# A change to a kernel

A Trainium2 kernel in Tile. Each change is traced through the code before it is run; then its result is given, and at the end why.

## The inputs

From the reference program:

~~~python
D_MODEL = 1024
BATCH = 1
SEQ = 512
DEPTH = 1
D_HEAD = 64
NSA_HEADS = 8
NSA_KV_HEADS = 2
NSA_GROUP = NSA_HEADS // NSA_KV_HEADS
D_NSA = NSA_HEADS * D_HEAD
D_KV = NSA_KV_HEADS * D_HEAD
N_BRANCH = 3
N_GATES = NSA_HEADS * N_BRANCH
CMP_BLOCK = 32
CMP_STRIDE = 16
CMP_HIDDEN = 256
SEL_BLOCK = 64
SEL_TOPK = 16
WINDOW = 512
Q_BLOCK = 64
GMLP_GROUPS = 8
GMLP_GROUP_DIM = 64
D_GMLP = GMLP_GROUPS * GMLP_GROUP_DIM
CHUNK = 128
D_MIX = D_NSA + D_GMLP
D_PROJ = D_NSA + 6 * D_KV + N_GATES + 2 * D_GMLP
SPLITS = (D_NSA, D_NSA + D_KV, D_NSA + 2 * D_KV, D_NSA + 3 * D_KV, D_NSA + 4 * D_KV, D_NSA + 5 * D_KV, D_NSA + 6 * D_KV, D_NSA + 6 * D_KV + N_GATES)
REL_BUCKETS = 32
REL_MAX_DIST = 128
D_FF = 2816
CONV_WIDTH = 3
EPS = 1e-6
NEG_INF = -1e30
FORCED_SCORE = 1e4
_first_inputs = first_inputs
_narrow_inputs = first_inputs
DEPTH_2 = 2
CHUNK_2 = 64
Q_BLOCK_2 = 128
ROPE_THETA = 10000.0
RMS_EPS = 1e-6
A_HEADS = D_MODEL // 128
A_HEAD_DIM = 64
IDX_HEADS = 8
def setup_inputs(seed=0):
    out = dict(first_inputs(seed))
    for name, value in second_inputs(seed + 1).items():
        if name != "x":
            out[name + "_2"] = value
    for name, value in third_inputs(seed + 2).items():
        if name != "x":
            out[name + "_3"] = value
    return out
def setup_inputs(seed=0):
    import zlib
    import numpy as np
    out = dict(_drawn_inputs(seed))
    spreads = {}
    factors = {'cmp_b1_k': 3.767, 'k_norm_cmp': 2.838}
    for name, (base, spread) in spreads.items():
        noise = np.random.default_rng([zlib.crc32(name.encode()), seed]).standard_normal(out[name].shape)
        drawn = base * np.exp(spread * noise) if base else spread * noise
        out[name] = jnp.asarray(drawn.astype(out[name].dtype))
    for name, factor in factors.items():
        out[name] = (out[name] * factor).astype(out[name].dtype)
    return out
~~~

## The kernel

This version passes the check below. Parts that the changes do not touch are left out, as marked.

~~~python
import math
from collections import deque
from contextlib import ExitStack
from functools import partial
import numpy as np
import concourse.bacc as bacc
import concourse.bass as bass
import concourse.tile as tile
from concourse import mybir
from concourse.bass_utils import run_bass_kernel_spmd
F32 = mybir.dt.float32
F32R = mybir.dt.float32r
# ... lines 13 to 17 left out
P = 128
T = 512
KT = 8
NT = 4
# ... lines 22 to 49 left out
def prep(i):
# ... lines 51 to 72 left out
    kc, vc, ks, vs, kw, vw = (w[:, 512 + 128 * j : 640 + 128 * j] for j in range(6))
# ... lines 74 to 99 left out
    for s in "kv":
        d.add("pe" + s, np.tile(i["cmp_pe_" + s][0].T, (2, 1)))
# ... lines 102 to 109 left out
    sb = np.repeat(i["sgu_b"][0].reshape(4, 2, 1, P), 64, axis=2).transpose(1, 2, 0, 3).reshape(P, 512)
    a["b1_sgub"] = np.ascontiguousarray(sb)
    a["b1_c"], a["b1_d"], a["b1_e"] = c.array(), d.array(), e.array()
    for l in range(2):
        w = i["w_in_2"][l]
        qa, ka, va, iq, ik, iw, qb, kb, vb = np.split(w, np.cumsum([512, 512, 512, 256, 32, 8, 512, 512])[:8], axis=1)
        n = f"b2{l}_"
        a[n + "win"] = kpieces(np.concatenate([iq, ik, ik, ik, ik, qa, ka, qb, kb], 1))
        a[n + "wtA"] = kmajor(np.concatenate([iw, va[:, :256]], 1))
        a[n + "wtB"] = kmajor(va[:, 256:])
        a[n + "wtC"] = np.concatenate([kmajor(vb[:, :256]), kmajor(vb[:, 256:])], 1)
        a[n + "wout"] = kpieces(i["w_out_2"][l])
# ... lines 122 to 134 left out
    for dim in (64, 32):
        inv = np.float32(10000.0) ** (-np.arange(0, dim, 2, dtype=np.float32) / np.float32(dim))
        ang = (np.arange(T, dtype=np.float32)[:, None] * inv[None, :]).T
# ... lines 138 to 140 left out
    cm = np.zeros((P, T), np.float32)
# ... lines 142 to 144 left out
    z, xbc, dt, qkv, gz, ga, gb, gs, gg = np.split(
# ... lines 146 to 168 left out
class Build:
    def __init__(self, tc, aps, offs, ctx):
        self.tc, self.nc, self.aps, self.offs = tc, tc.nc, aps, offs
        self.ctx = ctx
# ... lines 173 to 179 stand in the diff
    def t(self, shape, tag=None, bufs=None, dt=F32, name="t"):
        nm = self.n(name)
        return self.sb.tile(shape, dt, name=nm, tag=tag or nm, bufs=bufs or 1)
    def make_slots(self, n):
        self.slots = deque(range(n))
        self.rings = {}
        self.owned = {}
    def t512(self, dt=F32, name="t"):
        k = self.slots.popleft()
        v = self.t([P, T], tag=f"slot{k}", dt=dt, name=name)
        self.owned[id(v)] = (v, k)
        return v
    def free(self, *items):
        for it in items:
            if isinstance(it, (list, tuple)):
                self.free(*it)
            elif it is not None:
                self.slots.append(self.owned.pop(id(it))[1])
    def tmp(self, dt=F32, name="tmp"):
        return self.t([P, T], tag="tmp", bufs=self.TMP, dt=dt, name=name)
    def set_ring(self, **kinds):
        for kind, n in kinds.items():
            self.slots.extend(self.rings.pop(kind, ()))
            if n:
                self.rings[kind] = deque(self.slots.popleft() for _ in range(n))
    def r512(self, kind, dt=F32):
        ring = self.rings[kind]
        ring.rotate(-1)
        return self.t([P, T], tag=f"slot{ring[-1]}", dt=dt, name=kind)
    def small(self, n, dt=F32, name="sm"):
        return self.t([P, n], tag=f"small{n}", bufs=8 if n <= 8 else 2, dt=dt, name=name)
    def banks(self, **kinds):
        self.bank = {k: deque(v) for k, v in kinds.items()}
    def pst(self, kind="mm", name="p"):
        ring = self.bank[kind]
        ring.rotate(-1)
        return self.ps.tile([P, T], F32, name=self.n(name), tag=f"bank{ring[-1]}", bufs=1)
# ... lines 217 to 220 left out
    def load_pack(self, name, shared=None):
        ap = self.aps[name]
        if shared is not None:
            shared.append(self.t512(name="pack"))
# ... lines 225 to 229 left out
    def load_piece(self, ap):
        nc = self.nc
        n = ap.shape[1]
        raw = self.t([P, 1024], tag="wraw", bufs=self.WR, name="wraw")[:, :n]
        nc.sync.dma_start(raw, ap)
        hi, lo = (self.t([P, 1024], tag=tg, bufs=self.WS, dt=F32R, name=tg)[:, :n] for tg in ("whi", "wlo"))
        nc.scalar.copy(hi, raw)
        nc.vector.tensor_tensor(lo, raw, hi.bitcast(F32), op=ALU.subtract)
        return hi, lo
    def split(self, src, name="s", tiles=None):
        hi = self.t512(F32R, name + "h") if tiles is None else tiles[0]
        lo = self.t512(F32R, name + "l") if tiles is None else tiles[1]
        self.nc.scalar.copy(hi, src)
# ... lines 243 to 279 stand in the diff
    def scores(self, q, k, qt, masks, mx, sm):
        nc = self.nc
        n = P * (qt + 1)
        out = [self.pst("s", "s") for _ in range(2)]
# ... lines 284 to 290 stand in the diff
            nc.vector.tensor_tensor_reduce(
                t[:, :n], out[g][:, :n], masks[g], 1.0, 3e38, op0=ALU.add, op1=ALU.min, accum_out=mx[:, g : g + 1]
            )
            nc.scalar.activation(
                t[:, :n], t[:, :n], AF.Exp, bias=mx[:, g : g + 1], scale=-1.0, accum_out=sm[:, g : g + 1]
            )
            tb.append(t)
        return tb
    def turned(self, t, qt):
        nc = self.nc
        n = P * (qt + 1)
# ... lines 302 to 308 stand in the diff
    def rsqrt(self, y, v):
        nc = self.nc
        n = v.shape[-1]
        ti = self.t([P, n], tag=f"rsi{n}", bufs=2, dt=I32, name="rsi")
# ... lines 313 to 315 left out
        for _ in range(3):
            nc.vector.scalar_tensor_tensor(u, v, -0.5, y, op0=ALU.mult, op1=ALU.mult)
            nc.vector.tensor_tensor(u, u, y, op=ALU.mult)
            nc.vector.scalar_tensor_tensor(y, u, 1.5, y, op0=ALU.add, op1=ALU.mult)
# ... lines 320 to 326 stand in the diff
        self.nc.vector.tensor_copy(e, cols.unsqueeze(3).to_broadcast([P, NT, 2, 64]))
        return self.bcast_cols(lambda tt: e[:, tt].rearrange("p h d -> p (h d)"), tag)
    def stat(self, scale=None, ways=1):
        return {"acc": [], "n": 0, "scale": scale, "ways": ways}
    def stat_add(self, st, k, src):
        nc = self.nc
        scale = 1.0 if st["scale"] is None else st["scale"][:, k : k + 1]
        accs, i = st["acc"], st["n"] % st["ways"]
        if len(accs) <= i:
            accs.append(self.t512(name="sqacc"))
            nc.scalar.activation(accs[i], src, AF.Square, scale=scale)
        else:
            sq = self.tmp(name="sq")
            nc.scalar.activation(sq, src, AF.Square, scale=scale)
            eng = nc.vector if i else nc.gpsimd
            eng.tensor_tensor(accs[i], accs[i], sq, op=ALU.add)
        st["n"] += 1
    def col_sums(self, *accs):
# ... lines 345 to 351 stand in the diff
        return ps[:, :NT]
    def stat_end(self, st):
        v = self.small(4)
        self.nc.vector.tensor_scalar(v, self.col_sums(*st["acc"]), 1.0 / 1024, EPS, op0=ALU.mult, op1=ALU.add)
        self.free(st["acc"])
        r = self.t([P, NT], tag="rcol", bufs=4, name="rcol")
        self.rsqrt(r, v)
        return r
    def bcast_row(self, r):
        pb = self.bcast_cols(lambda tt: r[:, tt : tt + 1].to_broadcast([P, P]))
# ... lines 362 to 364 left out
    def norm_in(self, x, g, hi, lo):
        self.nc.scalar.activation(hi, x, AF.Copy, scale=g)
        self.nc.vector.scalar_tensor_tensor(lo, x, g, hi.bitcast(F32), op0=ALU.mult, op1=ALU.subtract)
    def xg_tiles(self):
        return [(self.t512(F32R, "xh"), self.t512(F32R, "xl")) for _ in range(KT)]
    def block1(self, x, B, first, g_next, stats):
        nc, C = self.nc, self.C
        self.banks(mm=(0, 1, 2), at=(3, 4), hd=(5,), rel=(6,), qss=(7,))
        self.set_ring(cmp=4)
        win, wtok, wv = self.aps["b1_win"], self.aps["b1_wtok"], self.aps["b1_wv"]
        st = self.stat(ways=2)
        xg = self.xg_tiles()
        for k in range(KT):
            self.norm_in(x[k], B["g_attn"][:, k : k + 1], *xg[k])
        second = self.load_piece(win[1])
        for k in range(KT):
# ... lines 381 to 384 left out
        rcol = self.stat_end(st)
        rbc = self.bcast_row(rcol)
        def proj(m, piece=None):
            ps = self.lin_T(win[m], xg, piece=piece)
# ... lines 389 to 391 left out
        qk, pss = [], self.pst("qss", "qss")
        def proj_qk(m):
            qk.append(proj(2 + m))
            sq = self.tmp(name="qsq")
            nc.scalar.activation(sq, qk[m], AF.Square)
            for tt in range(NT):
                nc.tensor.matmul(
                    pss[:, tt * 12 + 2 * m : tt * 12 + 2 * m + 2], sq[:, tt * P : (tt + 1) * P], C["blk2"],
                    start=True, stop=True,
                )
        def windows(src, s):
            pe = D["pe" + s]
            j2 = lambda ap: ap.rearrange("p (j n) -> p j n", j=8)
            blk = [j2(self.r512("cmp")) for _ in range(2)]
# ... lines 406 to 414 left out
            return [self.split(b.rearrange("p j n -> p (j n)"), "blk") for b in blk]
        hts = []
        def hidden(blk, s):
            ps = self.pst("hd", "hid")
            w1 = self.aps["b1_cw1" + s]
            for c in range(4):
                w = self.load_piece(w1[:, c * 1024 : (c + 1) * 1024])
                for j in range(4):
                    jj = c * 4 + j
                    b = [p[:, jj % 8 * 64 : jj % 8 * 64 + 64] for p in blk[jj // 8]]
                    self.mm3(ps[:64, :256], b, [p[:, j * 256 : (j + 1) * 256] for p in w], jj == 0, jj == 15)
# ... lines 426 to 429 left out
            pt = self.pst("hd", "hT")
            for j in range(2):
                nc.tensor.transpose(pt[:, j * 64 : (j + 1) * 64], h2[:, j * P : (j + 1) * P], C["ident"][:64, :64])
# ... lines 433 to 444 left out
        ps = self.pst("hd", "kcmp")
# ... lines 446 to 451 left out
        ps = self.pst("hd", "kcss")
# ... lines 453 to 458 left out
        ps = self.pst("hd", "kcb")
        nc.tensor.matmul(ps[:, :64], rk[:64].to_broadcast([64, P]), C["ident"][:64, :64], start=True, stop=True)
# ... lines 461 to 527 left out
        qs, ks = [], []
# ... lines 529 to 535 left out
        self.banks(mm=(0, 1, 2), at=(3, 4), hd=(5,), rel=(6, 7))
        for qt in range(NT):
            nv = 8 * qt + 7
            for g in range(2):
                ps = self.pst("rel", "sc")
                hs, ts, ns = slice(64 * g, 64 * g + 64), slice(qt * P, (qt + 1) * P), slice(32 * g, 32 * g + nv + 1)
# ... lines 542 to 547 left out
                mx = self.small(4)
# ... lines 549 to 554 left out
                sm = self.small(4)
                for r in range(4):
                    nc.scalar.activation(
                        pc[:, r, :nv], pc[:, r, :nv], AF.Exp, bias=mx[:, r : r + 1], scale=-1.0,
                        accum_out=sm[:, r : r + 1],
# ... lines 560 to 568 left out
                pt = self.pst("hd", "pcT")
                nc.tensor.transpose(pt[:, :P], pc.rearrange("p r n -> p (r n)"), C["ident"])
# ... lines 571 to 573 left out
        ss, g2 = self.small(4), []
# ... lines 575 to 587 left out
        for tt in range(NT):
# ... lines 589 to 623 left out
        mix = [None] * KT
        self.banks(mm=(0, 1), s=(2, 3, 4), tr=(5, 6), o=(7,), at=(2, 3, 4))
        self.set_ring(cmp=0, stile=6, pts=6)
        for r in range(4):
            O = self.pst("o", "O")
            for g in range(2):
                nc.tensor.matmul(O[64 * g : 64 * g + 64], vpad[:, g, r], pcT[g], start=True, stop=False)
            for br in range(2):
                for qt in range(NT):
                    N = P * (qt + 1)
                    mx, sm, f = self.small(2), self.small(2), self.small(2)
                    tb = self.scores(
                        qs[r], ks[br], qt, [strip[4 * g + r][:, 384 - P * qt :] for g in range(2)], mx, sm
                    )
                    nc.vector.reciprocal(f, sm)
                    gsel = gate[:, qt].rearrange("p (g r b) -> p g r b", g=2, b=3)[:, :, r, 1 + br]
                    nc.vector.tensor_tensor(f, f, gsel, op=ALU.mult)
                    pts = []
                    for g in range(2):
                        nc.vector.tensor_scalar(tb[g][:, :N], tb[g][:, :N], f[:, g : g + 1], None, op0=ALU.mult)
                        pts.append(self.turned(tb[g], qt))
                    for kt in range(qt + 1):
                        for g in range(2):
                            nc.tensor.matmul(
                                O[64 * g : 64 * g + 64, qt * P : N],
                                vtok[kt][:, br * P + 64 * g : br * P + 64 * g + 64], pts[g][:, kt * P : (kt + 1) * P],
                                start=False, stop=br == 1 and qt == 3 and kt == 3,
                            )
            self.free(qs[r], strip[r], strip[4 + r])
            mix[r] = self.split(O, "o")
# ... lines 654 to 657 left out
            else:
                ms = ((0, 1, 2), (3, 4, 5), (6, 7))[r - 1]
                self.out_proj(x, self.aps["b1_wout"][:, :, 512:], mix[4:], None, [], ms)
        self.free(ks, pcT, vtk, vps, mix[4:])
        self.set_ring(stile=0, pts=0)
        mix = mix[:4]
        st = self.stat()
        hg = self.out_proj(x, self.aps["b1_wout"][:, :, :512], mix, B["g_ffn"], [st])
        self.free(mix)
# ... lines 667 to 669 left out
        def ff(f):
            cv = []
            for h in range(2):
# ... lines 673 to 676 left out
                o = self.tmp(name="cv")
                nc.scalar.activation(
                    o, up, AF.Identity, scale=cw(2), bias=B["conv_b"][:, 2 * f + h : 2 * f + h + 1]
                )
                for j in (1, 2):
                    late = o[:, j:]
                    nc.vector.scalar_tensor_tensor(late, up[:, : T - j], cw(2 - j), late, op0=ALU.mult, op1=ALU.add)
                cv.append(o)
            nc.scalar.activation(cv[1], cv[1], AF.Silu)
            nc.vector.tensor_tensor(cv[0], cv[0], cv[1], op=ALU.mult)
            return self.split(cv[0], "act")
# ... lines 688 to 690 left out
    def rope(self, ps, dim, cs, sn):
        nc = self.nc
        o, t = (self.r512("rope") for _ in range(2))
        nc.scalar.copy(o, ps)
        for p in range(0, P, dim):
            for a, b in ((p, p + dim // 2), (p + dim // 2, p)):
                nc.scalar.dma_start(t[a : a + dim // 2], o[b : b + dim // 2])
        nc.gpsimd.tensor_tensor(o, o, cs, op=ALU.mult)
        nc.vector.tensor_tensor(t, t, sn, op=ALU.mult)
        nc.gpsimd.tensor_tensor(o, o, t, op=ALU.add)
        return o
# ... lines 702 to 708 stand in the diff
        rbc = self.bcast_row(rcol)
        def table(name):
            t = self.t512(name="tab")
            nc.sync.dma_start(t, self.aps[name])
            nc.vector.tensor_tensor(t, t, rbc, op=ALU.mult)
            return t
# ... lines 715 to 722 stand in the diff
            nc.vector.tensor_scalar(
# ... lines 724 to 731 stand in the diff
            nc.vector.match_replace(sc, m8, sc, -3e38)
        for qt in range(1, NT):
            N = P * (qt + 1)
            sc = self.t512(name="isc")
            msl.append(sc)
# ... lines 737 to 743 stand in the diff
                else:
                    r = self.tmp(name="relu")
                    nc.scalar.activation(r[:, :N], ps[:, :N], AF.Relu)
                    nc.vector.scalar_tensor_tensor(sc[:, :N], r[:, :N], w, sc[:, :N], op0=ALU.mult, op1=ALU.add)
            nc.gpsimd.memset(sc[:64, N - 64 : N], -BIG)
            masks.append(sc[:, :N])
            top += [partial(top8, sc[:, :N]) for _ in range(16)]
            top.append(
# ... lines 752 to 762 stand in the diff
                A["wtC"][:, c * 2048 : (c + 1) * 2048], 256, xg,
                lambda tt, ps: nc.scalar.activation(
                    vB[tt][:, c * 256 : (c + 1) * 256], ps, AF.Copy, scale=rcol[:, tt : tt + 1]
                ),
            )
        lam_init = 0.8 - 0.6 * math.exp(-0.3 * l)
        lp = self.tmp(name="lam")
        nc.sync.dma_start(lp[:, :256], self.aps[f"b2{l}_lam"])
        nc.vector.tensor_tensor(lp[:, :128], lp[:, :128], lp[:, 128:256], op=ALU.mult)
        ls, nlam = self.small(2), self.t([P, 1], tag="nlam", bufs=2, name="nlam")
        nc.vector.tensor_reduce(ls, lp[:, :128].rearrange("p (a d) -> p a d", a=2), axis=AX.X, op=ALU.add)
        le = self.small(2)
        nc.scalar.activation(le, ls, AF.Exp)
# ... lines 776 to 864 stand in the diff
        st2 = self.stat()
        hg = self.out_proj(x, A["wout"][:, :, :512], mix, G[f"g_ffn{l}"], [st2])
        self.free(mix)
        rbc2 = self.bcast_row(self.stat_end(st2))
        return self.ffn(x, lambda f: self.swiglu(A["wup"], f, hg, rbc2), A["wdn"], hg, rbc2, g_next, stats)
    def conv4(self, m, ps, rbc, Q, out):
        nc = self.nc
        up = self.r512("cv")
        nc.vector.tensor_tensor(up, ps, rbc, op=ALU.mult)
        cw = lambda j: Q["cw"][:, 4 * m + j : 4 * m + j + 1]
        nc.scalar.activation(out, up, AF.Copy, scale=cw(3))
        for j in (1, 2, 3):
            late = out[:, j:]
            nc.vector.scalar_tensor_tensor(late, up[:, : T - j], cw(3 - j), late, op0=ALU.mult, op1=ALU.add)
# ... lines 879 to 883 left out
    def block3(self, x, xg, rcol, Q, g_next, stats):
        nc, C = self.nc, self.C
        mm = nc.tensor.matmul
        win = self.aps["b3_win"]
        c4 = lambda ap: ap.rearrange("p (c i) -> p c i", c=NT)
        ts = lambda tt: slice(tt * P, (tt + 1) * P)
        per_head = lambda ap, h: ap[:, :, h].unsqueeze(2).to_broadcast([P, NT, P])
        self.banks(mm=(0, 1), at=(2, 3), kk=(4, 5), ss=(6,), lv=(7,))
        self.set_ring(row=3, cv=3)
        rows = self.tc.dram_tile([56, T], F32, name="rows")
        rbc = self.bcast_row(rcol)
        def spread(r, c0=0):
            t = self.r512("row")
            full = rows[:, :]
            nc.sync.dma_start(t[:, c0:], bass.AP(full.tensor, full.offset + r * T + c0, [[0, P], [1, T - c0]]))
            return t
        def to_rows(cols, n, r0):
            ps = self.pst("at", "rows")
            for tt in range(NT):
                nc.tensor.transpose(ps[:n, ts(tt)], cols[:, tt], C["ident"])
            t = self.tmp(name="rowt")[:n]
            nc.scalar.copy(t, ps[:n])
            nc.sync.dma_start(rows[r0 : r0 + n, :], t)
        ps = self.pst("at")
        wh, wl = self.load_piece(self.aps["b3_wsm"])
        for k in range(KT):
            s = slice(k * 32, (k + 1) * 32)
            self.mm3(ps[:32], (wh[:, s], wl[:, s]), xg[k], k == 0, k == KT - 1)
        raw = self.tmp(name="sv")[:32]
        nc.scalar.copy(raw, ps[:32])
        ps = self.pst("at", "svT")
        for tt in range(NT):
            nc.tensor.transpose(ps[:, tt * 32 : tt * 32 + 32], raw[:, ts(tt)], C["ident"][:32, :32])
        as_cols = lambda t, n: t[:, : NT * n].rearrange("p (t c) -> p t c", t=NT)
        csl = [self.t512(name="cols") for _ in range(2)]
# ... lines 919 to 921 left out
        v, y, zz, z2 = (as_cols(self.tmp(name="sv"), n) for n in (32, 24, 24, 24))
        nc.vector.tensor_tensor(
            v, as_cols(ps, 32), rcol.unsqueeze(2).to_broadcast([P, NT, 32]), op=ALU.mult
        )
        nc.scalar.activation(betac, v[:, :, 24:], AF.Tanh, scale=0.5)
        nc.vector.tensor_scalar(betac, betac, 0.5, 0.5, op0=ALU.mult, op1=ALU.add)
        ea = self.small(24)
        nc.scalar.activation(ea, Q["alog"], AF.Exp)
        v = v[:, :, :24]
        all4 = lambda ap: ap.unsqueeze(1).to_broadcast([P, NT, 24])
        nc.vector.tensor_tensor(v, v, all4(Q["dtb"]), op=ALU.add)
        nc.scalar.activation(y, v, AF.Abs)
        nc.scalar.activation(y, y, AF.Exp, scale=-1.0)
        nc.vector.tensor_scalar(zz, y, 2.0, None, op0=ALU.add)
        nc.vector.reciprocal(zz, zz)
# ... lines 937 to 948 left out
        ps = self.pst("at", "cum")
# ... lines 950 to 956 left out
        ps = self.pst("at", "last")
        mm(cols(ps), C["ident"][:, 127:128].to_broadcast([P, P]), cum2, start=True, stop=True)
        nc.vector.tensor_tensor(eend, cols(ps), cumc, op=ALU.subtract)
# ... lines 960 to 977 left out
        AT, pss = {}, self.pst("ss", "kss")
        for h in range(8):
            k = self.conv4(8 + h, self.lin_T(win[8 + h], xg), rbc, Q, self.t512(name="k"))
            nc.sync.dma_start(dK[h], k)
            sq = self.tmp(name="ksq")
# ... lines 983 to 1043 left out
        def levels(h):
            Th, TTh = half_T[h]
            T3, TT3, A3 = c4(Th), c4(TTh), c4(AT[h])
            xs = self.tmp(name="xlev")
# ... lines 1048 to 1099 left out
        self.banks(mm=(0, 1), at=(2,), tr=(3,), o=(4, 6), yo=(5, 7))
# ... lines 1101 to 1117 left out
        for g in range(2):
            Bg, Cg = BC[g], BC[2 + g]
            xs = xsg[4 * g : 4 * g + 4]
            pt = self.pst("tr", "Bt")
            for tt in range(NT):
                nc.tensor.transpose(pt[:, ts(tt)], Bg[:, ts(tt)], C["ident"])
# ... lines 1124 to 1132 left out
            for tt in range(NT):
                pt = self.pst("tr", "xt")
                for m in range(4):
                    nc.tensor.transpose(pt[:, m * P : (m + 1) * P], xs[m][:, ts(tt)], C["ident"])
# ... lines 1137 to 1195 left out
        self.banks(mm=(0, 1), at=(4,), tr=(2, 3), pv=(5, 6), lv=(5, 6), o=(7,))
# ... lines 1197 to 1205 left out
        def delta(h, q, vt, zt):
            TT3 = c4(TT[h])
            kn, em, ge = self.t512(name="kn"), self.t512(name="em"), spread(40 + h, P)
            nc.sync.dma_start(kn, dK[h])
            nc.sync.dma_start(em, dE[h])
            pt = self.pst("tr", "vt")
            for tt in range(NT):
                nc.tensor.transpose(pt[:, ts(tt)], vt[:, ts(tt)], C["ident"])
            vb, kbe, kd = vt, self.t512(name="kbe"), self.t512(name="kd")
            nc.vector.tensor_tensor(c4(vb), c4(pt), per_head(vbs, h), op=ALU.mult)
            pt = self.pst("tr", "kt")
            for tt in range(NT):
                nc.tensor.transpose(pt[:, ts(tt)], kn[:, ts(tt)], C["ident"])
# ... lines 1219 to 1223 left out
            qk = em
            nc.vector.tensor_tensor(qk, ps, em, op=ALU.mult)
            sq = self.tmp(name="qsq")
# ... lines 1227 to 1235 left out
            O = self.pst("o", "O")
            S, ss = None, self.small(4)
            for tt in range(NT):
# ... lines 1239 to 1246 left out
                if tt < 3:
# ... lines 1248 to 1256 left out
                    S = S2
# ... lines 1258 to 1262 left out
            oT = self.tmp(name="oT")
            nc.vector.tensor_tensor(c4(oT), c4(O), r.unsqueeze(2).to_broadcast([P, NT, P]), op=ALU.mult)
            pt = self.pst("tr", "oT")
            for tt in range(NT):
                nc.tensor.transpose(pt[:, ts(tt)], oT[:, ts(tt)], C["ident"])
# ... lines 1268 to 1277 left out
        for m in range(KT):
# ... lines 1279 to 1285 left out
        for h in range(8):
# ... lines 1287 to 1289 left out
            if h >= 3:
                gates.append(gate(60 + len(gates)))
        while len(gates) < 8:
            gates.append(gate(60 + len(gates)))
        self.set_ring(row=0, cv=0)
        mg = []
        for m in range(KT):
# ... lines 1297 to 1299 left out
            pt = self.tmp(name="part")
            nc.sync.dma_start(pt, dP[m])
            nc.gpsimd.tensor_tensor(t, t, pt, op=ALU.add)
            mg.append(self.scaled(t, 0.5, "mg"))
        self.free(yg, xg, rbc, gates, csl)
        st2 = self.stat()
        hg = self.out_proj(x, self.aps["b3_wout"], mg, Q["g_ffn"], [st2])
# ... lines 1307 to 1311 left out
    def swiglu(self, w, f, hg, rbc):
        nc = self.nc
        pg = self.lin_T(w[2 * f], hg)
        g = self.tmp(name="g")
# ... lines 1316 to 1320 left out
        return self.split(g, "act")
    def ffn(self, x, ff, wdn, hg, rbc, g_next, stats):
        h = FF // 2
        act = [ff(f) for f in range(h)]
        self.out_proj(x, wdn[:, :, : h * P], act, None, [])
# ... lines 1326 to 1328 left out
        r = self.out_proj(x, wdn[:, :, h * P :], act, g_next, stats)
        self.free(act)
        return r
    def out_proj(self, x, w, xs, g, stats, ms=range(KT)):
        nc = self.nc
        hg = []
        for m in ms:
            ps = self.lin_T(w[m], xs)
            nc.vector.tensor_tensor(x[m], x[m], ps, op=ALU.add)
            if g is not None:
                t = (self.t512(F32R, "xh"), self.t512(F32R, "xl"))
                self.norm_in(x[m], g[:, m : m + 1], *t)
                hg.append(t)
            for st in stats:
                self.stat_add(st, m, x[m])
        return hg
    def gelu2(self, x, out):
        nc = self.nc
        nc.scalar.activation(out, x, AF.Square)
        nc.vector.scalar_tensor_tensor(out, out, 1.0 / 0.044715, x, op0=ALU.add, op1=ALU.mult)
# ... lines 1349 to 1357 stand in the diff
        b.TMP, b.WR, b.WS = 4, 4, 3
        b.banks(mm=(0, 1), at=(2, 3, 4), s=(2, 3, 4), tr=(5, 6), o=(7,))
        nc = tc.nc
        b.make_slots(NS)
        x = [b.t([P, T], name=f"x{k}") for k in range(KT)]
        if stage in (1, 3):
            B = b.load_pack("b1_c")
            first = b.load_piece(aps["b1_win"][0])
            for k in range(KT):
                nc.sync.dma_start(x[k], aps["xT"][:, k])
            b.C, G, Q = (b.load_pack(n) for n in ("cst", "b2_c", "b3_c"))
            st = b.stat()
            xg = b.block1(x, B, first, G["g_mix0"], [st])
        else:
            b.C, G, Q = (b.load_pack(n) for n in ("cst", "b2_c", "b3_c"))
            for k in range(KT):
                nc.sync.dma_start(x[k], aps["xT"][:, k])
        if stage == 2:
            st = b.stat()
            xg = b.xg_tiles()
            for k in range(KT):
                b.norm_in(x[k], G["g_mix0"][:, k : k + 1], *xg[k])
                b.stat_add(st, k, x[k])
        if stage in (2, 3):
            st1 = b.stat()
            xg = b.block2(0, x, xg, st, G, G["g_mix1"], [st1])
            st2 = b.stat()
            gfm = b.t([P, KT], name="gfm")
            nc.vector.tensor_tensor(gfm, G["g_final"], Q["g_mix"], op=ALU.mult)
            st3 = b.stat(G["g_final"])
            xg = b.block2(1, x, xg, st1, G, gfm, [st2, st3])
            r1 = b.stat_end(st2)
            v, r2 = b.small(4), b.small(4)
# ... lines 1391 to 1397 left out
            for k in range(KT):
                nc.vector.scalar_tensor_tensor(x[k], x[k], G["g_final"][:, k : k + 1], rbc, op0=ALU.mult, op1=ALU.mult)
            b.free(rbc)
        if stage in (3, 4):
            if stage == 4:
                st = b.stat()
                xg = b.xg_tiles()
                for k in range(KT):
                    b.norm_in(x[k], Q["g_mix"][:, k : k + 1], *xg[k])
# ... lines 1407 to 1409 left out
            b.block3(x, xg, r2, Q, None, [st])
            rbc = b.bcast_row(b.stat_end(st))
            for k in range(KT):
                nc.vector.scalar_tensor_tensor(x[k], x[k], Q["g_out"][:, k : k + 1], rbc, op0=ALU.mult, op1=ALU.mult)
        for k in range(KT):
            nc.sync.dma_start(out[:, k], x[k])
def kernel(**inputs):
    arrays, offs = prep(inputs)
    nc = bacc.Bacc("TRN2", target_bir_lowering=False, num_devices=1)
    aps, feed = {}, {}
    for name, a in arrays.items():
        feed["in_" + name] = a
        aps[name] = nc.dram_tensor("in_" + name, a.shape, mybir.dt.from_np(a.dtype), kind="ExternalInput").ap()
    out = nc.dram_tensor("out_y", (P, KT, T), F32, kind="ExternalOutput").ap()
    with tile.TileContext(nc) as tc:
        build(tc, aps, offs, out)
    r = run_bass_kernel_spmd(nc, [feed], core_ids=[0])
    y = np.asarray(r.results[0]["out_y"])
    return np.ascontiguousarray(y.transpose(2, 1, 0).reshape(1, T, KT * P))
~~~

## The check

Each version is built for the chip and then run in the instruction-level simulator with its race detector on. The run must end, and the outputs must be finite and agree with the reference within bounds. A version can fail by a data race, a semaphore race, a deadlock, NaN or inf, wrong values, a read of memory that it has not written, or a refusal by the build. The simulator fills memory that was never written with NaN and refuses most reads of bytes that still belong to an earlier tile. Tile gives a tile its slot at its first write; tiles of one tag take their slots in the order in which the code first writes them, while other ready work may be reordered; a deadlock over slots is found when the kernel is built.

## Change 1, to the kernel above

~~~diff
--- before.py
+++ after.py
@@ -173,7 +173,13 @@
         self.uid = 0
         self.sb = ctx.enter_context(tc.tile_pool(name="sb", bufs=1))
         self.ps = ctx.enter_context(tc.tile_pool(name="ps", bufs=1, space=PSUM))
-        self.nsplit = 0
+        self.pinned = False
+    def pe(self, ins):
+        return self.tc.keep_in_program_order(ins) if self.pinned else ins
+    def mm(self, *a, **k):
+        self.pe(self.nc.tensor.matmul(*a, **k))
+    def tp(self, *a):
+        self.pe(self.nc.tensor.transpose(*a))
     def n(self, s):
         self.uid += 1
         return f"{s}_{self.uid}"
@@ -243,37 +249,50 @@
         self.nc.vector.tensor_tensor(lo, src, hi.bitcast(F32), op=ALU.subtract)
         return hi, lo
     def lin_T(self, ap, xs, tag="mm", piece=None):
+        return last_of(self.lin_steps(ap, xs, tag, piece))
+    def lin_steps(self, ap, xs, tag="mm", piece=None):
         nk = len(xs)
-        out = self.pst(tag)
+        out = None
         k = 0
         while k < nk:
             c = min(8, nk - k)
             wh, wl = piece or self.load_piece(ap[:, k * P : (k + c) * P])
+            out = out or self.pst(tag)
             for j in range(c):
                 s = slice(j * P, (j + 1) * P)
                 self.mm3(out, (wh[:, s], wl[:, s]), xs[k + j], k + j == 0, k + j == nk - 1)
+                yield out
             k += c
-        return out
-    def lin_tok(self, ap, n, xs, done):
+    def lin_tok(self, *args):
+        last_of(self.tok_steps(*args))
+    def tok_steps(self, ap, n, xs, done, wide=1):
         c = 1024 // n
-        pieces = [self.load_piece(ap[:, k * n : min(k + c, KT) * n]) for k in range(0, KT, c)]
-        mm = self.nc.tensor.matmul
-        for tt in range(NT):
-            ps = self.pst("mm")[:, :n]
-            ts = slice(tt * P, (tt + 1) * P)
-            for k in range(KT):
-                wh, wl = pieces[k // c]
-                s = slice((k % c) * n, (k % c + 1) * n)
-                mm(ps, xs[k][0][:, ts], wh[:, s], start=k == 0, stop=False)
-                mm(ps, xs[k][0][:, ts], wl[:, s], start=False, stop=False)
-                mm(ps, xs[k][1][:, ts], wh[:, s], start=False, stop=k == KT - 1)
-            done(tt, ps)
+        mm = self.mm
+        for t0 in range(0, NT, wide):
+            pss = [self.pst("mm")[:, :n] for _ in range(wide)]
+            for k0 in range(0, KT, c):
+                kn = min(c, KT - k0)
+                if t0 == 0:
+                    pieces = [] if k0 == 0 else pieces
+                    pieces.append(self.load_piece(ap[:, k0 * n : (k0 + kn) * n]))
+                wh, wl = pieces[k0 // c]
+                for tt, ps in enumerate(pss, t0):
+                    ts = slice(tt * P, (tt + 1) * P)
+                    for k in range(k0, k0 + kn):
+                        s = slice((k - k0) * n, (k - k0 + 1) * n)
+                        mm(ps, xs[k][0][:, ts], wh[:, s], start=k == 0, stop=False)
+                        mm(ps, xs[k][0][:, ts], wl[:, s], start=False, stop=False)
+                        mm(ps, xs[k][1][:, ts], wh[:, s], start=False, stop=k == KT - 1)
+                        if k % 2:
+                            yield
+            for tt, ps in enumerate(pss, t0):
+                done(tt, ps)
     def scaled(self, o, scale, name):
         t = self.t512(F32R, name + "h"), self.t512(F32R, name + "l")
         self.norm_in(o, scale, *t)
         return t
     def mm3(self, out, w, x, start=True, stop=True):
-        mm = self.nc.tensor.matmul
+        mm = self.mm
         mm(out, w[0], x[0], start=start, stop=False)
         mm(out, w[0], x[1], start=False, stop=False)
         mm(out, w[1], x[0], start=False, stop=stop)
@@ -284,7 +303,7 @@
         for c, (i, j) in enumerate(((0, 0), (0, 1), (1, 0))):
             for g in range(2):
                 hs = slice(64 * g, 64 * g + 64)
-                nc.tensor.matmul(out[g][:, :n], q[i][hs, qt * P : n], k[j][hs, :n], start=c == 0, stop=c == 2)
+                self.mm(out[g][:, :n], q[i][hs, qt * P : n], k[j][hs, :n], start=c == 0, stop=c == 2)
         tb = []
         for g in range(2):
             t = self.r512("stile")
@@ -302,7 +321,7 @@
         pt = self.pst("tr", "tr")
         for kt in range(qt + 1):
             ks = slice(kt * P, (kt + 1) * P)
-            nc.tensor.transpose(pt[:, ks], t[:, ks], self.C["ident"])
+            self.tp(pt[:, ks], t[:, ks], self.C["ident"])
         o = self.r512("pts")
         nc.scalar.copy(o[:, :n], pt[:, :n])
         return o
@@ -320,7 +339,7 @@
     def bcast_cols(self, col_of_tt, tag="at"):
         ps = self.pst(tag, "bc")
         for tt in range(NT):
-            self.nc.tensor.matmul(ps[:, tt * P : (tt + 1) * P], col_of_tt(tt), self.C["ident"], start=True, stop=True)
+            self.mm(ps[:, tt * P : (tt + 1) * P], col_of_tt(tt), self.C["ident"], start=True, stop=True)
         return ps
     def bcast_pairs(self, cols, tag="at"):
         e = self.tmp(name="bexp").rearrange("p (t h d) -> p t h d", t=NT, h=2)
@@ -345,7 +364,7 @@
         ps = self.pst("at", "ss")
         for tt in range(NT):
             for i, a in enumerate(accs):
-                self.nc.tensor.matmul(
+                self.mm(
                     ps[:, tt : tt + 1], a[:, tt * P : (tt + 1) * P], self.C["ones"],
                     start=i == 0, stop=i == len(accs) - 1,
                 )
@@ -702,7 +721,7 @@
     def block2(self, l, x, xg, st, G, g_next, stats):
         nc, C = self.nc, self.C
         A = {k: self.aps[f"b2{l}_{k}"] for k in ("win", "wtA", "wtB", "wtC", "wout", "wup", "wdn")}
-        self.banks(mm=(0, 1), s=(2, 3, 4), tr=(5,), o=(6, 7), at=(7,))
+        self.banks(mm=(0, 1, 5, 6), s=(2, 3, 4), at=(7,))
         self.set_ring(stile=6, pts=4, rope=4)
         cmask = self.load_t512("b2_cmask")
         rcol = self.stat_end(st)
@@ -715,8 +734,11 @@
         ci, si, cs, sn = (table(n) for n in ("b2_cos32", "b2_sin32", "b2_cos64", "b2_sin64"))
         self.free(rbc)
         rotated = lambda m, dim, c, s: self.rope(self.lin_T(A["win"][m], xg), dim, c, s)
-        idx = [self.split(rotated(m, 32, ci, si), "idx") for m in range(3)]
+        idx = [self.split(rotated(m, 32, ci, si), "idx") for m in (2, 0, 1)]
         self.free(ci, si)
+        heads = lambda q, k: (
+            self.scaled(rotated(q, 64, cs, sn), -0.125, "q"), self.split(rotated(k, 64, cs, sn), "k")
+        )
         vA = [self.t512(name="vA") for _ in range(NT)]
         iw = self.t([P, NT, 8], tag="iw", bufs=2, name="iw")
         def doneA(tt, ps):
@@ -724,8 +746,10 @@
                 iw[:, tt], ps[:, :8], rcol[:, tt : tt + 1], 1.0 / 16, op0=ALU.mult, op1=ALU.mult
             )
             nc.scalar.activation(vA[tt][:, :256], ps[:, 8:264], AF.Copy, scale=rcol[:, tt : tt + 1])
-        self.lin_tok(A["wtA"], 264, xg, doneA)
-        masks, msl, top, last = [cmask[:, 384:]], [], [], [None]
+        self.lin_tok(A["wtA"], 264, xg, doneA, 4)
+        order = [(11, 15), (12, 16), (13, 17), (14, 18), (3, 7), (4, 8), (5, 9), (6, 10)]
+        qk = {0: heads(*order[0])}
+        masks, msl, top = [cmask[:, 384:]], [], []
         def top8(sc):
             m8 = self.t([P, 8], tag="m8", bufs=4, name="m8")
             nc.vector.max(m8, sc)
@@ -737,7 +761,7 @@
             for h in range(8):
                 hs = slice(32 * (h % 4), 32 * (h % 4) + 32)
                 ps = self.pst("s", "is")
-                self.mm3(ps[:, :N], [p[hs, qt * P : N] for p in idx[h // 4]], [p[hs, :N] for p in idx[2]])
+                self.mm3(ps[:, :N], [p[hs, qt * P : N] for p in idx[1 + h // 4]], [p[hs, :N] for p in idx[0]])
                 w = iw[:, qt, h : h + 1]
                 if h == 0:
                     nc.vector.tensor_scalar(sc[:, :N], ps[:, :N], 0.0, w, op0=ALU.max, op1=ALU.mult)
@@ -752,11 +776,7 @@
                 partial(nc.vector.tensor_scalar, sc[:, :N], sc[:, :N], -2e38, BIG, op0=ALU.is_gt, op1=ALU.mult)
             )
         self.free(idx)
-        heads = lambda q, k: (
-            self.scaled(rotated(q, 64, cs, sn), -0.125, "q"), self.split(rotated(k, 64, cs, sn), "k")
-        )
         mix = [None] * KT
-        qk = [heads(11, 15)]
         vB = [self.t512(name="vB") for _ in range(NT)]
         for c in range(2):
             self.lin_tok(
@@ -776,89 +796,131 @@
         nc.vector.scalar_tensor_tensor(nlam, le[:, 1:2], -lam_init, le[:, :1], op0=ALU.add, op1=ALU.subtract)
         gsub = self.t([P, 1], tag="gsub", bufs=2, name="gsub")
         nc.vector.tensor_scalar(gsub, G[f"g_sub{l}"], 1.0 - lam_init, None, op0=ALU.mult)
-        def attend_diff(h, q, k):
-            O = self.pst("o", "O")
-            s0, ss = self.small(4), self.small(4)
-            sq = self.tmp(name="osq")
-            for qt in range(NT):
-                N, ts = P * (qt + 1), slice(qt * P, (qt + 1) * P)
-                mx, sm, f = self.small(2), self.small(2), self.small(1)
-                tb = self.scores(q, k, qt, [cmask[:, T - N :]] * 2, mx, sm)
-                nc.vector.reciprocal(f, sm[:, 1:2])
-                nc.vector.scalar_tensor_tensor(f, f, nlam, sm[:, :1], op0=ALU.mult, op1=ALU.mult)
-                last[0] = nc.vector.scalar_tensor_tensor(
-                    tb[0][:, :N], tb[1][:, :N], f, tb[0][:, :N], op0=ALU.mult, op1=ALU.add
+        self.banks(mm=(0, 1), s=(2, 3, 4), tr=(5,), o=(6, 7), at=(7,))
+        state, tails, at = {}, [], [0]
+        def diff_scores(u, qt):
+            N = P * (qt + 1)
+            if qt == 0:
+                state[u] = self.small(4), self.small(4), self.tmp(name="osq")
+            mx, sm, f = self.small(2), self.small(2), self.small(1)
+            tb = self.scores(*qk[u], qt, [cmask[:, T - N :]] * 2, mx, sm)
+            nc.vector.reciprocal(f, sm[:, 1:2])
+            nc.vector.scalar_tensor_tensor(f, f, nlam, sm[:, :1], op0=ALU.mult, op1=ALU.mult)
+            nc.vector.scalar_tensor_tensor(tb[0][:, :N], tb[1][:, :N], f, tb[0][:, :N], op0=ALU.mult, op1=ALU.add)
+            nc.gpsimd.tensor_copy(state[u][0][:, qt : qt + 1], sm[:, :1])
+            return tb[:1]
+        def diff_values(u, qt, pts):
+            if qt == 0:
+                O[u] = self.pst("o", "O")
+            s0, ss, sq = state[u]
+            ts = slice(qt * P, (qt + 1) * P)
+            for kt in range(qt + 1):
+                self.mm(
+                    O[u][:, ts], pts[0][:, kt * P : (kt + 1) * P], vB[kt][:, u * P : (u + 1) * P],
+                    start=kt == 0, stop=kt == qt,
                 )
-                nc.gpsimd.tensor_copy(s0[:, qt : qt + 1], sm[:, :1])
-                pts = self.turned(tb[0], qt)
-                for kt in range(qt + 1):
-                    nc.tensor.matmul(
-                        O[:, ts], pts[:, kt * P : (kt + 1) * P], vB[kt][:, h * P : (h + 1) * P], start=kt == 0, stop=kt == qt
-                    )
-                nc.scalar.activation(sq[:, ts], O[:, ts], AF.Square, accum_out=ss[:, qt : qt + 1])
-            self.free(q, k)
+            nc.scalar.activation(sq[:, ts], O[u][:, ts], AF.Square, accum_out=ss[:, qt : qt + 1])
+            if qt < 3:
+                return
             v, r = self.small(4), self.small(4)
             nc.vector.scalar_tensor_tensor(v, s0, EPS, s0, op0=ALU.mult, op1=ALU.mult)
             nc.vector.scalar_tensor_tensor(v, ss, 1.0 / 128, v, op0=ALU.mult, op1=ALU.add)
             self.rsqrt(r, v)
             c4 = lambda ap: ap.rearrange("p (c i) -> p c i", c=NT)
             ob = self.tmp(name="ob")
-            nc.vector.tensor_tensor(c4(ob), c4(O), r.unsqueeze(2).to_broadcast([P, NT, P]), op=ALU.mult)
-            pt = self.pst("tr", "oT")
-            for qt in range(NT):
-                ts = slice(qt * P, (qt + 1) * P)
-                nc.tensor.transpose(pt[:, ts], ob[:, ts], C["ident"])
-            mix[4 + h] = self.scaled(pt, gsub, "o")
-        def attend_sparse(m, q, k, O, qts):
-            for qt in qts:
-                N = P * (qt + 1)
-                mx, sm, f = self.small(2), self.small(2), self.small(2)
-                tb = self.scores(q, k, qt, [masks[qt]] * 2, mx, sm)
-                nc.vector.reciprocal(f, sm)
-                pts = []
+            nc.vector.tensor_tensor(c4(ob), c4(O[u]), r.unsqueeze(2).to_broadcast([P, NT, P]), op=ALU.mult)
+            def tail():
+                pt = self.pst("tr", "oT")
+                for qt in range(NT):
+                    ts = slice(qt * P, (qt + 1) * P)
+                    self.tp(pt[:, ts], ob[:, ts], C["ident"])
+                mix[4 + u] = self.scaled(pt, gsub, "o")
+            tails.append((at[0] + TA, tail))
+        def sparse_scores(u, qt):
+            N = P * (qt + 1)
+            mx, sm, f = self.small(2), self.small(2), self.small(2)
+            tb = self.scores(*qk[u], qt, [masks[qt]] * 2, mx, sm)
+            nc.vector.reciprocal(f, sm)
+            for g in range(2):
+                nc.vector.tensor_scalar(tb[g][:, :N], tb[g][:, :N], f[:, g : g + 1], None, op0=ALU.mult)
+            return tb
+        def sparse_values(u, qt, pts):
+            m = u - 4
+            if qt == 0:
+                O[u] = self.pst("o", "O")
+            for kt in range(qt + 1):
                 for g in range(2):
-                    nc.vector.tensor_scalar(tb[g][:, :N], tb[g][:, :N], f[:, g : g + 1], None, op0=ALU.mult)
-                    pts.append(self.turned(tb[g], qt))
-                for kt in range(qt + 1):
-                    for g in range(2):
-                        nc.tensor.matmul(
-                            O[64 * g : 64 * g + 64, qt * P : N], vA[kt][:, (2 * m + g) * 64 : (2 * m + g + 1) * 64],
-                            pts[g][:, kt * P : (kt + 1) * P], start=kt == 0, stop=kt == qt,
-                        )
+                    self.mm(
+                        O[u][64 * g : 64 * g + 64, qt * P : (qt + 1) * P],
+                        vA[kt][:, (2 * m + g) * 64 : (2 * m + g + 1) * 64],
+                        pts[g][:, kt * P : (kt + 1) * P], start=kt == 0, stop=kt == qt,
+                    )
             if qt == 3:
-                self.free(q, k)
-                mix[m] = self.split(O, "o")
-        order = [(11, 15), (12, 16), (13, 17), (14, 18), (3, 7), (4, 8), (5, 9), (6, 10)]
-        out_a = lambda ms: self.out_proj(x, A["wout"][:, :, 512:], mix[4:], None, [], ms)
-        for u in range(8):
-            if u < 7:
-                qk.append(heads(*order[u + 1]))
-            if u == 6:
-                self.free(xg, cs, sn)
-            if u < 4:
-                attend_diff(u, *qk[u])
-                if u == 0:
-                    for f in top[:34]:
-                        f()
-                elif u == 3:
-                    with self.tc.issue_after(last[0].ins):
-                        for f in top[34:]:
-                            f()
-            elif u == 5:
-                Os = [self.pst("o", "O") for _ in range(2)]
-                for qts in (range(3), [3]):
-                    for m in range(2):
-                        attend_sparse(m, *qk[4 + m], Os[m], qts)
-            elif u > 5:
-                attend_sparse(u - 4, *qk[u], self.pst("o", "O"), range(NT))
-            if u == 3:
+                mix[m] = self.split(O[u], "o")
+        def heads_steps(u):
+            qk[u] = []
+            for i, m in enumerate(order[u]):
+                for j, ps in enumerate(self.lin_steps(A["win"][m], xg)):
+                    if j == KT - 1:
+                        o = self.rope(ps, 64, cs, sn)
+                        qk[u].append(self.split(o, "k") if i else self.scaled(o, -0.125, "q"))
+                    yield
+        def filling():
+            for u in (1, 2, 4, 3, 5, 6, 7):
+                if u == FB:
+                    yield from self.tok_steps(
+                        A["wtB"], 256, xg,
+                        lambda tt, ps: nc.scalar.activation(vA[tt][:, 256:], ps, AF.Copy, scale=rcol[:, tt : tt + 1]),
+                    )
+                yield from heads_steps(u)
+            self.free(xg, cs, sn)
+            for m in range(KT):
+                for j, ps in enumerate(self.lin_steps(A["wout"][m][:, 512:], mix[4:])):
+                    if j == 3:
+                        nc.vector.tensor_tensor(x[m], x[m], ps, op=ALU.add)
+                    yield
+        fill = filling()
+        done_f = [0]
+        def feed(n):
+            for _ in range(n):
+                if done_f[0] >= 128 and None in mix[4:]:
+                    return
+                if next(fill, 0) != 0:
+                    done_f[0] += 1
+        plan = [tuple(map(int, p)) for p in PLAN.split()]
+        O, tbs = {}, {}
+        def scores(j):
+            if j < len(plan):
+                u, qt = plan[j]
+                while u not in qk or len(qk[u]) < 2:
+                    feed(1)
+                tbs[j] = (diff_scores if u < 4 else sparse_scores)(u, qt)
+                if qt == 3:
+                    self.free(qk[u])
+        self.pinned = True
+        for j in range(LA):
+            scores(j)
+        feed(F0)
+        for j, (u, qt) in enumerate(plan):
+            want = F0 + (j + 1) * (160 - F0) // len(plan) - done_f[0]
+            scores(j + LA)
+            for f in top[TC[j] : TC[j + 1]]:
+                f()
+            feed(want // 3)
+            pts = []
+            for t in tbs.pop(j):
+                pts.append(self.turned(t, qt))
+                feed(want // 3)
+            at[0] = j
+            while tails and tails[0][0] <= j:
+                tails.pop(0)[1]()
+            feed(F0 + (j + 1) * (160 - F0) // len(plan) - done_f[0])
+            (diff_values if u < 4 else sparse_values)(u, qt, pts)
+            if (u, qt) == (3, 3):
                 self.free(vB)
-                self.lin_tok(
-                    A["wtB"], 256, xg,
-                    lambda tt, ps: nc.scalar.activation(vA[tt][:, 256:], ps, AF.Copy, scale=rcol[:, tt : tt + 1]),
-                )
-            if u >= 5:
-                out_a(((), (0, 1, 2), (3, 4, 5), (6, 7))[u - 4])
+        for _ in fill:
+            pass
+        self.pinned = False
         self.free(vA, msl, cmask, mix[4:])
         self.set_ring(stile=0, pts=0, rope=0)
         mix = mix[:4]
@@ -1349,9 +1411,16 @@
         nc.scalar.activation(out, out, AF.Tanh, scale=0.044715 * GELU_C)
         nc.vector.scalar_tensor_tensor(out, out, 1.0, x, op0=ALU.add, op1=ALU.mult)
         return out
+def last_of(steps):
+    for r in steps:
+        pass
+    return r
 def bass_strided(ap, dims):
     return bass.AP(ap.tensor, ap.offset, [list(ap.ap[0])] + [list(d) for d in dims])
 NS = 66
+PLAN = "00 01 02 03 10 11 12 13 20 21 22 23 40 41 42 30 31 32 33 43 50 51 52 53 60 61 62 63 70 71 72 73"
+TC = [min(51, 3 * j) for j in range(33)]
+FB, F0, LA, TA, T0 = 6, 16, 2, 3, 3
 def build(tc, aps, offs, out, stage=3, x0=None):
     with ExitStack() as ctx:
         b = Build(tc, aps, offs, ctx)
~~~

### Trace

1. The diff, in order.
- `pe`, `mm`, `tp`: wrappers that pin PE instructions when `self.pinned`; `nsplit` goes.
- `lin_T`/`lin_steps`: generator, one yield per k; `pst` after the first piece.
- `lin_tok`/`tok_steps`: generator, `wide` banks at once, pieces loaded lazily.
- `mm3`, `scores`, `turned`, `bcast_cols`, `col_sums`: use the wrappers.
- `block2`: banks first `mm=(0, 1, 5, 6)`, later `mm=(0, 1), s=(2, 3, 4), tr=(5,), o=(6, 7), at=(7,)`; `idx` order (2, 0, 1); `qk` a dict; wtA four wide; attention split into scores, values and tail stages, with projections as `fill`.
- Module: `last_of`, `PLAN`, `TC`, `FB, F0, LA, TA, T0`.

2. Generators. `last_of` needs one yield: eight k give eight, and four `mix` entries give four. `tok_steps` yields on odd k, four per token tile. For nk = 11, `out = out or self.pst(tag)` is evaluated a second time with a tile; an ordinary object is truthy, so the same bank keeps accumulating.

3. wtA: n = 264, c = 3, pieces at k0 = 0, 3, 6 with kn = 3, 3, 2. Each is at most 792 columns of 1024, and the three pieces fit `WS` = 3. The four tiles lie in banks 0, 1, 5, 6. Does interleaving spoil the accumulation? The Trainium skill's PSUM page confines a first-matmul clear to one 2 KiB bank, and each group has its own bank. The index `(k - k0) * n` matches each piece's start. wtB has c = 4 and two pieces, within three buffers.

4. `idx`: list order 2, 0, 1 puts the shared key at `idx[0]` and the queries at `idx[1 + h // 4]`, and the changed `mm3` line names exactly those. `heads(*order[0])` runs after `cs, sn` exist and before `self.free(idx)`, which releases other tiles.

5. Fill length: seven heads of 16 steps, wtB 16, output 8 × 4 = 32; sum 160, which agrees with the constant. Heads finish at 16 (u1), 32 (u2), 48 (u4), 64 (u3), 80 (u5), wtB 96, 112 (u6), 128 (u7). `next(fill, 0) != 0` counts a yielded None, since None differs from 0. At the guard's 128 the generator sits at the last yield of u7, so `mix[4:]` is not sliced early.

6. Can `while u not in qk or len(qk[u]) < 2` spin? The count after trip j is 16 + floor(4.5(j+1)). Unit 1 is asked for at j = 2 (25 done, needs 16); u4 at j = 10 (61, needs 48); u3 at j = 13 (74, needs 64); u7 at j = 26 (133, needs 128). The guard needs `mix[4:]` full: tails fall at j = 6, 10, 14 and 21, while 128 is reached at j = 24. No spin.

7. Masks: `top` holds 3 × 17 = 51 calls. Before trip j, min(51, 3j) have been emitted. Unit (4,1), plan index 13, is scored in trip 11: 33 emitted, 17 needed. (4,2) in trip 12: 36 emitted, 34 needed. (4,3) in trip 17: 51. `scores(j + LA)` precedes that trip's `top` calls, and the counts hold even so. `TC` has 33 entries, so `TC[32]` exists.

8. `stile` ring: two tiles per unit, six entries. In trip j units j, j+1 and j+2 are live when `scores(j + LA)` is written: six exactly. Unit j+3 reuses j's pair in trip j+1, after `turned` of j. `pts`: at most two per trip out of four. `rope`: two per call out of four, each consumed before the next-but-one call.

9. O banks: `rotate(-1)` gives O0=6, O1=7, O2=6, O4=7, O3=6, O5=7, O6=6, O7=7. O4 spans trips 12 to 19 in bank 7 while O3 takes trips 15 to 18 in bank 6; O5 starts at trip 20 after `mix[m] = self.split(O[u], "o")` in 19. In bank 7, no `at` user is called inside the pinned stretch. In sparse values the two groups lie in partitions 0–63 and 64–127, different quadrants. Diff groups in one bank are each finished before the next `start`, and a clear leaves data standing.

10. Tags `small4` and `tmp`: s0 and ss live from scores to (u,3). Allocations run s0₁, ss₁, v₀, r₀, s0₂, ss₂, v₁, r₁; v₁ displaces s0₀, already consumed, with eight buffers. `tmp` carries `osq` and `ob`: by first writes osq0, ob0, osq1, ob1, and `ob` is read three trips later, at most three live of four. `tail` closes over per-call `u` and `ob`.

11. Slots: rings 14, `xg` 16, `cmask` 1, `cs`/`sn` 2, `vA` 4, `isc` 3, `vB` 4 make 44. Worst trip, j = 15: q/k of u3, u4 and u5, 12, plus three mix pairs, 6: total 62 of 66. Before pinning, 44 − 4 for `vB` + `qk[0]` 4 + `idx` 6 = 50. No empty deque.

12. Freed data: `self.free(qk[u])` follows the last scores of u in code. `vB` goes after (3,3), the last diff unit. `xg, cs, sn` go after u7. `vA` columns 256 up are written by step 97 (trip 17); unit 6 reads them from trip 24. The final wtB `done` runs on the resume after yield 96, which still precedes that.

13. Does pinning PE order produce a deadlock? Each wait found (slot, `tr` bank 5 between two `turned` calls, mm banks 0/1, weight buffers) points at an instruction earlier in code, so a PE queue in that order has no cycle to close. Within one `scores` call the two row tiles write separate `s` banks, so the row-tile collision of the PSUM page is not met between them. `keep_in_program_order` itself is not visible, nor are any left-out uses of `nsplit`; neither is guessed at.

14. Output: `A["wout"][m][:, 512:]` equals the former `[:, :, 512:]` indexed by m; `j == 3` adds the finished sum to `x[m]`. The remaining `for _ in fill` ends the generator before `mix[4:]` is freed.

15. Weighing: no fault emerged. The riskiest accesses are the mask read of (4,2), closed by `TC` giving 36 against 34, and the full `stile` ring, closed by `turned` of j preceding the scores of j+3. The forecast is a pass, with residual doubt on the unseen pinning call.

Verdict before the run: it passes the check (chance of passing: 85 in 100).

### Result

The version passed the check.

## Why change 1 passed

A near version deadlocked:

~~~text
DeadlockException: Deadlock detected!
Tile whi_1896_8651 (needed by I-8653, InstTensorCopy from kernel.py::242) is waiting for a slot of tag 'whi' of pool 'sb' (bufs=3); all of that tag's slots are held by whi_1800_8274, whi_1831_8391, whi_1861_8509.
Tile wraw_1967_8919 (needed by I-8920, InstDMACopy from kernel.py::240) is waiting for a slot of tag 'wraw' of pool 'sb' (bufs=4); all of that tag's slots are held by wraw_1895_8649, wraw_1929_8773, wraw_1937_8803, wraw_1952_8859.
Tile O_1814_8331 (needed by I-8332, InstMatmult from kernel.py::180) is waiting for a slot of tag 'bank7' of pool 'ps' (bufs=1); all of that tag's slots are held by O_1711_7904.
[cut]
~~~

From that version to this one:

~~~diff
--- before.py
+++ after.py
@@ -867,5 +867,5 @@
                     yield
         def filling():
-            for u in (1, 2, 4, 5, 3, 6, 7):
+            for u in (1, 2, 4, 3, 5, 6, 7):
                 if u == FB:
                     yield from self.tok_steps(
@@ -919,4 +919,6 @@
             if (u, qt) == (3, 3):
                 self.free(vB)
+        for _ in fill:
+            pass
         self.pinned = False
         self.free(vA, msl, cmask, mix[4:])
@@ -1417,6 +1419,6 @@
     return bass.AP(ap.tensor, ap.offset, [list(ap.ap[0])] + [list(d) for d in dims])
 NS = 66
-PLAN = "00 01 02 03 10 11 12 13 20 21 22 23 40 41 42 50 51 52 30 31 32 33 43 53 60 61 62 63 70 71 72 73"
-TC = [min(51, 2 * j + j // 3) for j in range(33)]
+PLAN = "00 01 02 03 10 11 12 13 20 21 22 23 40 41 42 30 31 32 33 43 50 51 52 53 60 61 62 63 70 71 72 73"
+TC = [min(51, 3 * j) for j in range(33)]
 FB, F0, LA, TA, T0 = 6, 16, 2, 3, 3
 def build(tc, aps, offs, out, stage=3, x0=None):
~~~

The place most likely to break was the two-bank `o` ring under pinned PE order. Each unit takes its bank at qt 0 (`O[u] = self.pst("o", "O")`) and gives it up only after qt 3. By `rotate(-1)` the banks go 6, 7, 6 to units 0, 1, 2, then 7 to unit 4. This version's `PLAN` starts unit 3 next: bank 6, free since unit 2 ended. Unit 5 takes bank 7 at trip 20, after `43` at trip 19.

The near version's `PLAN` put `50 51 52` before `30`. Unit 5 took bank 6, so unit 3 needed bank 7 at trip 18, while unit 4 held it until `43` at trip 22. With matmuls kept in program order, unit 3's first matmul waits for matmuls queued behind it. The message matches: `O_1814_8331` waits for `bank7`, held by `O_1711_7904`, likely units 3 and 4. The `whi` and `wraw` waits are likely downstream of the stalled PE.

The rule rests on code and message; the body of `keep_in_program_order` is not printed.

The new `TC` closes another fault (not run): at trip 12 the old formula gave 28 `top` calls, while the mask of (4,2) needs 34.

On a chip. No chip run of this version is shown, and a pass in the simulator leaves that open.

The trace in hindsight. No step's conclusion is false, but step 10 orders `small4` by the `tile()` calls. By first writes ss₂ comes after r₁, so counting from s0₀ the ninth tile is r₁, not v₁; s0₀ is consumed by then either way. Step 9 decided it: it ran the `o` ring and found "O5 starts at trip 20 after" the split in 19, which is what the near version's order broke. Recounting confirms 160 fill steps, 62 slots at j = 15, and 36 emitted against 34 in step 7. Step 7 also covers the second place where the near version was wrong, though no run shows it. Step 13's freedom from a cycle rested on the unseen pinning call; the pass settles that this version builds and runs in the simulator, and that left-out uses of `nsplit` do not stop it.

To carry over. When units are interleaved under a pinned engine order, walk a rotating bank ring in plan order and check that each unit's last use of a bank comes before the next owner's first write. Check also that work emitted by a count table, such as `TC`, reaches the needed count before its reader.
